# A change to a kernel

A Trainium2 kernel in raw Bass. Each change is traced through the code before it is run; then its result is given, and at the end why.

## The inputs

From the reference program:

~~~python
D_MODEL = 1024
BATCH = 1
SEQ = 512
DEPTH = 2
CTX_LEN = 256
GRID_W = 64
Q_BLOCK = 128
RET_CHUNK = 128
ROPE_BASE = 10000.0
NORM_EPS = 1e-6
N_MOD = 6
RET_HEADS = 4
RET_DK = 128
RET_DV = 256
RET_DECAY_START = 5.0
RET_BWD_OFFSET = 0.5
MLA_HEADS = 8
MLA_Q_RANK = 256
MLA_KV_RANK = 256
MLA_NOPE = 64
MLA_ROPE = 32
MLA_V = 128
GQA_HEADS = 8
GQA_KV_HEADS = 2
GQA_HD = 128
FFN_HIDDEN = ((8 * D_MODEL + 3 * 256 - 1) // (3 * 256)) * 256
RET_W = RET_HEADS * RET_DV
MLA_W = MLA_HEADS * MLA_V
GQA_W = GQA_HEADS * GQA_HD
N_BRANCH = 3
IN_SIZES = (
    RET_HEADS * RET_DK,
    RET_HEADS * RET_DK,
    RET_W,
    RET_W,
    MLA_Q_RANK,
    MLA_KV_RANK,
    MLA_ROPE,
    GQA_W,
    GQA_KV_HEADS * GQA_HD,
    GQA_KV_HEADS * GQA_HD,
    N_BRANCH * D_MODEL,
)
IN_DIM = sum(IN_SIZES)
kernel_name = 'hybrid_ret_mla_gqa_dit_trunk'
_drawn_inputs = setup_inputs
def setup_inputs(seed: int = 0) -> dict:
    key = jax.random.key(seed)
    ks = jax.random.split(key, 22)
    f32 = jnp.float32
    D = D_MODEL
    def normal(k, shape, s=1.0):
        return jax.random.normal(k, shape, f32) * s
    def dense(k, shape, fan_in, gain=1.0):
        return jax.random.normal(k, shape, f32) * (gain * fan_in ** -0.5)
    def norm_gain(k, shape):
        return 1.0 + 0.02 * jax.random.normal(k, shape, f32)
    return {
        'x': normal(ks[0], (BATCH, SEQ, D)),
        'c': normal(ks[1], (BATCH, D)),
        'ctx': normal(ks[2], (BATCH, CTX_LEN, D)),
        'c_ctx': normal(ks[3], (D,)),
        'w_mod': dense(ks[4], (DEPTH, D, N_MOD * D), D, 0.5),
        'b_mod': normal(ks[5], (DEPTH, N_MOD * D), 0.02),
        'g_mix': norm_gain(ks[6], (DEPTH, D)),
        'w_in': dense(ks[7], (DEPTH, D, IN_DIM), D),
        'g_mla_q': norm_gain(ks[8], (DEPTH, MLA_Q_RANK)),
        'g_mla_kv': norm_gain(ks[9], (DEPTH, MLA_KV_RANK)),
        'w_mla_qb': dense(ks[10], (DEPTH, MLA_Q_RANK, MLA_HEADS * (MLA_NOPE + MLA_ROPE)), MLA_Q_RANK),
        'w_mla_kvb': dense(ks[11], (DEPTH, MLA_KV_RANK, MLA_HEADS * (MLA_NOPE + MLA_V)), MLA_KV_RANK),
        'g_gqa_q': norm_gain(ks[12], (DEPTH, GQA_HD)),
        'g_gqa_k': norm_gain(ks[13], (DEPTH, GQA_HD)),
        'w_ret_o': dense(ks[14], (DEPTH, RET_W, D), RET_W),
        'w_mla_o': dense(ks[15], (DEPTH, MLA_W, D), MLA_W),
        'w_gqa_o': dense(ks[16], (DEPTH, GQA_W, D), GQA_W),
        'w_out': dense(ks[17], (DEPTH, D, D), D),
        'g_ffn': norm_gain(ks[18], (DEPTH, D)),
        'w_ffn_in': dense(ks[19], (DEPTH, D, 2 * FFN_HIDDEN), D),
        'w_ffn_out': dense(ks[20], (DEPTH, FFN_HIDDEN, D), FFN_HIDDEN),
        'g_final': norm_gain(ks[21], (D,)),
    }
def setup_inputs(seed=0):
    import zlib
    import numpy as np
    out = dict(_drawn_inputs(seed))
    spreads = {}
    factors = {'g_mix': 8.0,
     'g_mla_q': 8.0,
     'g_mla_kv': 8.0,
     'w_mla_qb': 2.944,
     'g_gqa_q': 8.0,
     'g_gqa_k': 8.0,
     'g_ffn': 6.684,
     'g_final': 2.743}
    for name, (base, spread) in spreads.items():
        noise = np.random.default_rng([zlib.crc32(name.encode()), seed]).standard_normal(out[name].shape)
        drawn = base * np.exp(spread * noise) if base else spread * noise
        out[name] = jnp.asarray(drawn.astype(out[name].dtype))
    for name, factor in factors.items():
        out[name] = (out[name] * factor).astype(out[name].dtype)
    return out
~~~

## The kernel

This version passes the check below. Parts that the changes do not touch are left out, as marked.

~~~python
from contextlib import ExitStack
import numpy as np
import concourse.bass as bass
from concourse import mybir
F32 = mybir.dt.float32
F32R = mybir.dt.float32r
ALU = mybir.AluOpType
ACT = mybir.ActivationFunctionType
AX = mybir.AxisListType
P = 128
D = 1024
LAT = 512
# ... lines 13 to 15 left out
KT = D // P
# ... lines 17 to 31 left out
CH = KT * P
# ... lines 33 to 77 left out
    def phase(kind, layer, turns, per, once=(), **args):
# ... lines 79 to 82 left out
    for layer in range(DEPTH):
        full = layer < DEPTH - 1
        nt = TOK if full else LAT
# ... lines 86 to 147 left out
    for n, (ph, after) in enumerate(zip(phases, phases[1:])):
# ... lines 149 to 160 left out
    def v(self, name, k=0):
        per = self.per.get(name, 0)
        at = self.base.get(name, 0) + k
        return at + self.i * per if per else at
# ... lines 165 to 172 left out
        self.at, self.ka, self.nq, self.first = at, ka, nq, first
    def v(self, name, m):
        n = self.nq // 2 if name[0] == "y" else self.nq
        return self.at.v(name, self.ka * n + m + 1 + (0 if self.first else LAG.get(name, 0)))
# ... lines 177 to 198 left out
def build(nc, a):
    ctx = ExitStack()
    with ctx:
        def sb(name, shape, dt=F32):
            return ctx.enter_context(nc.sbuf_tensor(name, shape, dt))
        sems = {}
        def sem(name):
            if name not in sems:
                sems[name] = ctx.enter_context(nc.semaphore(name))
            return sems[name]
        at = (nc.sbuf_base + 31) // 32 * 32
# ... lines 210 to 213 left out
        at = (nc.sbuf_base + 31) // 32 * 32
# ... lines 215 to 217 left out
        raw = sb("raw", [P, 2, CH])
# ... lines 219 to 221 left out
        at = (nc.sbuf_base + 31) // 32 * 32
        vraw = nc.alloc_sbuf_tensor_at("vraw", [P, 2, TOK], F32, offset=at)
        q2h, q2l = sb("q2h", [P, TOK], F32R), sb("q2l", [P, TOK], F32R)
        at = (nc.sbuf_base + 31) // 32 * 32
# ... lines 226 to 229 left out
        at = (nc.sbuf_base + 31) // 32 * 32
# ... lines 231 to 233 left out
        at = (nc.sbuf_base + 31) // 32 * 32
# ... lines 235 to 239 left out
        prob_f = prob[:, :, :].rearrange("p a b -> p (a b)")
        vraw_f = vraw[:, :, :].rearrange("p a b -> p (a b)")
        def rows_of(ph):
            x0 = 2 * TOK if ph["kind"] == "merge" else 0
            return vraw_f[:, 0:CH] if ph["kind"] == "merge" and not ph["begun"] else mraw[:, :], prob_f[:, x0:x0 + CH]
# ... lines 245 to 250 left out
        sel = sb("sel", [P, 2])
# ... lines 252 to 258 left out
        ps = ctx.enter_context(nc.psum_tensor("ps", [P, 8 * LAT], F32))
        BANK = LAT
# ... lines 261 to 267 left out
        def pair(slot):
            return ps[:, 2 * BANK * slot:2 * BANK * slot + TOK]
        AUX = 2
        TRANS = 2 * BANK
        SCORES = (4 * BANK, 6 * BANK)
        OUTS = SCORES[1] + TOK
        QSUM = SCORES[0] + TOK
        def early(t, s):
            j = 2 * t + s
            return early_y[:, j, :] if j < 12 else early_v[:, j - 12, :] if j < 15 else early_p[:, :]
        def by_tile(v, t):
            return v.rearrange("p (s t) u -> p s t u", t=KT)[:, :, t, :]
        ROW = 5 * BANK
        FOLD = (6 * BANK, 7 * BANK)
# ... lines 282 to 287 left out
        def held(j):
            return gheld[bass.ds(j, 1)].rearrange("a p n -> (a p) n")
        def spilled(j):
            return gspill[bass.ds(j, 1)].rearrange("a p n -> (a p) n")
        xspill = nc.dram_tensor("xspill", (D, TOK), F32, kind="Internal").ap()
        block = ctx.enter_context(nc.Block())
        @block.sync
# ... lines 295 to 303 stand in the diff
                for s in range(2):
                    sp.wait_ge(sem("w_lo"), 2 * i + (s - 1))
                    src = a["stream"][bass.ds(2 * i + s, 1)].rearrange("a p n -> (a p) n")
                    sp.dma_start(raw[:, s, :], src).then_inc(sem(f"raw_in{s}"), 16)
            sp.wait_ge(sem("out_done"), 16 * KT)
        @block.scalar
        def _(act):
            def split(at, k):
                s = at.slot(k)
                act.wait_ge(sem(f"raw_in{s}"), at.half(k) * 16)
                used = at.v("chunk", k - 1)
                if not isinstance(used, int) or used > 0:
                    act.wait_ge(sem("product"), used)
                act.activation(wh[:, s, :], raw[:, s, :], ACT.Copy).then_inc(sem("w_hi"), 1)
            def plain(at, kc, slot, dst, rows=P, nt=TOK):
                act.wait_ge(sem("product"), at.v("chunk", kc + 1))
                act.activation(dst[0:rows, 0:nt], pair(slot)[0:rows, 0:nt], ACT.Copy).then_inc(sem("e_hi"), 1)
# ... lines 321 to 324 left out
            def roped(at, kc, kv, kf, slot, dst, rows, r0, nt, scale=1.0, before=lambda: None):
                act.wait_ge(sem("product"), at.v("chunk", kc + 1))
                act.wait_ge(sem("v_lo"), at.v("v_lo", kv))
                act.activation(tmp[0:rows, 0, 0:nt], pair(slot)[0:rows, 0:nt], ACT.Copy,
# ... lines 329 to 331 left out
                act.activation(dst[r0:rows, 0:nt], tmp[r0:rows, 0, 0:nt], ACT.Copy).then_inc(sem("v_hi"), 1)
# ... lines 333 to 337 left out
            def attend(at, ka, nt, scale, home, fill=lambda n: None, first=False, last=False):
                c = Tiles(at, ka, nt // P, first)
                for n in range(c.steps(last)):
                    m = n - 2
                    if c.has(m):
                        st = c.span(m)
                        act.wait_ge(sem("t_ready"), c.v("t_ready", m))
                        act.activation(pth[:, 0:st, (m % 2) * P:(m % 2) * P + P],
                                       ps[:, TRANS:TRANS + st * P].rearrange("p (s q) -> p s q", q=P),
                                       ACT.Copy).then_inc(sem("t_hi"), 1)
                    if n < c.nq:
# ... lines 349 to 354 left out
                        act.activation(prob[:, c.prob(n), 0:w], ps[:, s0:s0 + w], ACT.Exp, bias=nm[:, n:n + 1],
# ... lines 356 to 359 left out
            def y_hi(c, b, home):
                col = 2 * P * (b % (c.nq // 2))
                act.wait_ge(sem("y_ready"), c.v("y_ready", b))
                act.activation(yh[:, bass.ds(home(b), 1), col:col + 2 * P], ps[:, OUTS:OUTS + 2 * P],
                               ACT.Copy).then_inc(sem("y_hi"), 1)
            def spill(at, kc, f, kg, nt, full, slot, held_at, skip):
                act.wait_ge(sem("product"), at.v("chunk", kc + 1))
# ... lines 367 to 369 left out
                row = spilled(at.v("g_row", kg - skip)) if held_at is None else held(held_at)
                if full:
                    stage, row, value = prob[:, 3, 0:nt], row[:, 0:nt], pair(slot)[:, 0:nt]
                else:
                    a = nt // (TOK - LAT)
                    stage = side[:, 0:a, LAT:TOK]
                    row = row[:, 0:nt].rearrange("p (a n) -> p a n", a=a)
                    value = pair(slot)[:, 0:nt].rearrange("p (a n) -> p a n", a=a)
                act.activation(stage, value, ACT.Copy).then_inc(sem(f"free{slot}"), 1)
                act.wait_ge(sem(f"free{slot}"), at.v(f"free{slot}", f + 1))
                act.dma_start(row, stage).then_inc(sem("g_out"), 16)
            def mla_head(at, c0, f0, kp, kg, par, nt, raws=MLA_RAWS, query=True, held_at=None, skip=0):
                q, pieces, k, v = mla_steps(nt // P, raws)
                ck = c0 + 1 + raws
                widths = (nt, TOK) if held_at is None else (nt, nt)
                qslot = 0 if held_at is None else 1
                def fill(n):
                    if query and n == q and held_at is None:
                        split(at, c0 + 1)
                    if query and n == q:
                        act.wait_ge(sem("product"), at.v("chunk", c0 + 1))
                        act.wait_ge(sem("v_lo"), at.v("v_lo", kp))
                        act.activation(tmp[:, 0, 0:nt], pair(qslot)[:, 0:nt], ACT.Copy).then_inc(sem(f"free{qslot}"), 1)
                    for j, steps in enumerate(pieces):
                        if n == steps[0] and not (qslot and j == 0):
                            split(at, c0 + query + j + 1)
                        if n == steps[-1]:
                            spill(at, c0 + query + j, f0 + query + j if held_at is None else j, kg + j,
                                  widths[j], nt > LAT, j if qslot else 0,
                                  None if held_at is None else held_at + j, skip)
                    if query and n == q + 2:
                        act.wait_ge(sem("v_full"), at.v("v_full", kp + 1))
                        act.activation(queries[par][0][:, 0:nt], tmp[:, 0, 0:nt], ACT.Copy).then_inc(sem("v_hi"), 1)
                    if query and n == k:
                        act.wait_ge(sem("k_ready"), at.v("k_ready", kp + 1))
                        act.activation(keys[par][0][0:MLA_NOPE, :], pair(0)[0:MLA_NOPE, :], ACT.Copy).then_inc(
# ... lines 406 to 411 left out
            def gqa_query(at, c0, f0, kq, kg, par, nt, layer, raws=GQA_RAWS, query=True, held_at=None, skip=0):
                col = layer * G_LAYER + 2 * KT + 2 * RKT
                qs, pieces = gqa_steps(nt // P, raws, held_at is not None)
                def fill(n):
                    if query and n == 0 and held_at is None:
                        split(at, c0 + 1)
                    for j, steps in enumerate(pieces):
                        if n == steps[0]:
                            split(at, c0 + query + j + 1)
                    if query and n == qs[-1]:
                        act.wait_ge(sem("product"), at.v("chunk", c0 + 1))
                        act.wait_ge(sem("v_lo"), at.v("v_lo", kq))
                        act.activation(tmp[:, 0, 0:nt], pair(0)[:, 0:nt], ACT.Copy, scale=gains[:, col:col + 1])
                        act.activation(tmp[:, 2, 0:nt], pair(0)[:, 0:nt], ACT.Square).then_inc(sem("free0"), 1)
                    if query and n == gqa_stat(nt // P):
                        act.wait_ge(sem("v_stat"), at.v("v_stat", kq + 1))
                        act.activation(qsc[:, par, 0:nt // P], ps[:, QSUM:QSUM + nt // P], ACT.Sqrt,
                                       bias=eps[:, :], scale=1.0 / GQA_HD).then_inc(sem("v_std"), 1)
                    if query and n == gqa_stat(nt // P) + 1:
                        act.wait_ge(sem("v_full"), at.v("v_full", kq + 1))
                        act.activation(queries[par][0][:, 0:nt], tmp[:, 0, 0:nt], ACT.Copy).then_inc(
                            sem("v_hi"), 1)
                    for j, steps in enumerate(pieces):
                        if n == steps[-1]:
                            spill(at, c0 + query + j, f0 + query + j if held_at is None else j, kg + j,
# ... lines 437 to 445 left out
            def mod_row(at, km):
                act.wait_ge(sem("m_prod"), at.v("m_prod", km + 1))
                act.activation(tmp[:, 2, (km % 2) * P:(km % 2 + 1) * P], ps[:, ROW:ROW + P],
                               ACT.Copy).then_inc(sem("m_row"), 1)
            def root(at, n, dst, src):
                if at.v("chunk") < NCHUNK:
# ... lines 452 to 455 left out
            def norm_hi(at, t, layer, gi, nt):
                act.wait_ge(sem("n_t1"), at.v("n_t1", t + 1))
                for u, (r0, r1) in enumerate(ranges(nt)):
                    ins = act.activation(hh[:, t, r0:r1], tmp[:, t % 2, r0:r1], ACT.Identity,
                                         bias=mods[:, layer, 3 * gi * KT + t, u:u + 1])
                ins.then_inc(sem("n_hi"), 1)
# ... lines 462 to 472 left out
            for dst, name in ((gains[:, :], "gains"), (bmod[:, :, :], "bmod"),
                              (ident[:, :], "ident"), (sel[:, :], "sel")):
# ... lines 475 to 480 left out
            for ph in PHASES:
                kind, layer, at, end = ph["kind"], ph["layer"], At(ph), At(ph, end=True)
                nt, turns = ph.get("nt"), ph["turns"]
                if kind == "start":
                    for t in range(KT):
                        act.wait_ge(sem(f"x_first{t}"), 16)
                        if t >= 3:
# ... lines 488 to 504 stand in the diff
                    gi = 0 if ph["first"] else 1
                    if layer and ph["first"]:
                        for t in range(KT):
                            act.dma_start(xspill[t * P:(t + 1) * P, :], xz[:, t, :]).then_inc(sem("x_out"), 16)
                    act.wait_ge(sem("mod"), at.v("mod"))
                    for t in range(KT):
                        norm_hi(at, t, layer, gi, nt)
                elif kind == "mla_in":
# ... lines 513 to 515 left out
                    for j, (nt_j, which) in enumerate(((TOK if layer < DEPTH - 1 else LAT, 0), (TOK, 1))):
                        for k in range(RKT):
                            if j + k:
                                split(at, 2 * j + k + 1)
                            act.wait_ge(sem("product"), at.v("chunk", 2 * j + k + 1))
# ... lines 521 to 524 left out
                            act.activation(tmp[:, k, 0:nt_j], pair(k)[:, 0:nt_j], ACT.Copy)
# ... lines 526 to 532 left out
                        for k in range(RKT):
                            act.wait_ge(sem("v_norm"), at.v("v_norm", 2 * j + k + 1))
                            act.activation(ranks[:, which, 0, k, 0:nt_j], tmp[:, k, 0:nt_j],
                                           ACT.Copy).then_inc(sem("v_hi"), 1)
# ... lines 537 to 540 left out
                    act.activation(k2h[MLA_NOPE:P, :], tmp[MLA_NOPE:P, 0, :], ACT.Copy).then_inc(
# ... lines 542 to 562 left out
                elif kind == "gqa_in":
                    act.wait_ge(sem("free1"), at.v("free1"))
                    act.dma_start(rope[:, :, :], a["rope"][0]).then_inc(sem("tab_in"), 16)
                    for j in range(GQA_KV):
                        if j == 0:
                            split(at, 1)
                        act.wait_ge(sem("product"), at.v("chunk", 2 * j + 1))
                        act.wait_ge(sem("v_lo"), at.v("v_lo", j))
                        act.activation(tmp[:, 0, :], pair(0)[:, :], ACT.Copy)
                        act.activation(tmp[:, 1, :], pair(0)[:, :], ACT.Square).then_inc(sem("free0"), 1)
                        split(at, 2 * j + 2)
                        act.wait_ge(sem("product"), at.v("chunk", 2 * j + 2))
                        act.activation(prob[:, 0, :], pair(1)[:, :], ACT.Copy).then_inc(sem("free1"), 1)
# ... lines 576 to 578 left out
                        act.activation(vh[:, j, :], pair(1)[:, :], ACT.Copy).then_inc(sem("vt_hi"), 1)
                        act.wait_ge(sem("v_full"), at.v("v_full", j + 1))
                        act.activation(keys[j][0][:, :], tmp[:, 0, :], ACT.Copy).then_inc(sem("v_hi"), 1)
# ... lines 582 to 607 left out
                elif kind == "ret":
                    act.wait_ge(sem("free1"), at.v("free1"))
                    split(at, 1)
                    def turn(i, h, last=False):
# ... lines 612 to 615 left out
                        act.wait_ge(sem("product"), t.v("chunk", 1))
                        act.activation(tmp[:, 0, 0:nt], pair(0)[:, 0:nt], ACT.Copy).then_inc(sem("free0"), 1)
# ... lines 618 to 623 left out
                        act.activation(vh_f[:, :], ps[:, 5 * BANK:8 * BANK], ACT.Copy).then_inc(sem("vt_hi"), 1)
                        act.wait_ge(sem("v_full"), t.v("v_full", 1))
                        act.activation(qh[:, 0:nt], tmp[:, 0, 0:nt], ACT.Copy).then_inc(sem("v_hi"), 1)
# ... lines 627 to 629 left out
                        act.wait_ge(sem("product"), t.v("chunk", 3))
                        act.activation(tmp[:, 1, 0:nt], pair(0)[:, 0:nt], ACT.Silu).then_inc(sem("free0"), 1)
                        units = 8 if nt > LAT else 6
                        for u in range(units):
# ... lines 634 to 637 left out
                            act.activation(pth_f[:, (u % 3) * LAT:(u % 3) * LAT + w], prob[:, u % 3, 0:w],
                                           ACT.Copy).then_inc(sem("rs_hi"), 1)
# ... lines 640 to 654 left out
                        for e in range(2):
                            act.wait_ge(sem("v_full"), t.v("v_full", 3 + e))
                            act.activation(yh[:, bass.ds(4 * i + (2 * h + e), 1), 0:nt], prob[:, e, 0:nt],
                                           ACT.Copy).then_inc(sem("v_hi"), 1)
# ... lines 659 to 663 left out
                elif kind == "z":
                    first_load(ph["out"])
                    act.wait_ge(sem("mg_add"), at.v("mg_add"))
                    for t in range(KT + 2):
                        if t < KT:
                            act.activation(yh[:, t, 0:nt], xz[:, t, 0:nt], ACT.Copy).then_inc(sem("z_hi"), 1)
# ... lines 670 to 699 left out
                elif kind == "ffn":
                    first_load(ph["out"])
                    def turn(i, paired=False):
                        t = At(ph, i)
                        for k in range(2):
                            if not paired or k:
                                split(t, 2 * k + 1)
                            act.wait_ge(sem("product"), t.v("chunk", 2 * k + 1))
# ... lines 708 to 711 left out
                            act.activation(yh[:, bass.ds(2 * i + k, 1), 0:nt], prob[:, k, 0:nt],
                                           ACT.Copy).then_inc(sem("f_hi"), 1)
# ... lines 714 to 723 left out
        def _(dve):
            def split(at, k):
                s = at.slot(k)
                dve.wait_ge(sem("w_hi"), at.v("chunk", k + 1))
                dve.tensor_tensor(wl[:, s, :], raw[:, s, :], wh[:, s, :].bitcast(F32), ALU.subtract).then_inc(
                    sem("w_lo"), 1)
# ... lines 730 to 745 left out
            def attend(at, ka, nt, scale, home, fill=lambda n: None, first=False, last=False):
                c = Tiles(at, ka, nt // P, first)
                for n in range(c.steps(last)):
                    if n < c.nq:
# ... lines 750 to 752 left out
                        dve.tensor_reduce(mx[:, n:n + 1], ps[:, s0:s0 + w], AX.X, ALU.max).then_inc(
# ... lines 754 to 763 left out
                    if c.has(m):
                        st = c.span(m)
                        cols = slice((m % 2) * P, (m % 2) * P + P)
                        dve.wait_ge(sem("t_hi"), c.v("t_hi", m))
                        dve.tensor_tensor(ptl[:, 0:st, cols],
                                          ps[:, TRANS:TRANS + st * P].rearrange("p (s q) -> p s q", q=P),
                                          pth[:, 0:st, cols].bitcast(F32), ALU.subtract).then_inc(sem("t_lo"), 1)
# ... lines 771 to 773 left out
            def y_lo(c, b, home):
                dve.wait_ge(sem("y_hi"), c.v("y_hi", b))
                col = 2 * P * (b % (c.nq // 2))
                cols = slice(col, col + 2 * P)
                dve.tensor_tensor(yl[:, bass.ds(home(b), 1), cols], ps[:, OUTS:OUTS + 2 * P].unsqueeze(1),
                                  yh[:, bass.ds(home(b), 1), cols].bitcast(F32),
# ... lines 780 to 783 left out
            def sine(at, kp, r0):
                mid = (r0 + P) // 2
                for src, dst in ((slice(r0, mid), slice(mid, P)), (slice(mid, P), slice(r0, mid))):
# ... lines 787 to 798 left out
            def mla_head(at, c0, f0, kp, kg, par, nt, raws=MLA_RAWS, query=True, alone=False):
                q, pieces, k, v = mla_steps(nt // P, raws)
                qslot = 1 if alone else 0
                def fill(n):
                    if query and n == q and not alone:
                        split(at, c0 + 1)
# ... lines 805 to 808 left out
                    for j, steps in enumerate(pieces):
                        if n == steps[0] and not (qslot and j == 0):
                            split(at, c0 + query + j + 1)
# ... lines 812 to 815 left out
                    if query and n == v - 1:
                        split(at, c0 + raws + 2)
# ... lines 818 to 820 left out
            def gqa_query(at, c0, f0, kq, kg, par, nt, raws=GQA_RAWS, query=True, alone=False):
                nq = nt // P
                qs, pieces = gqa_steps(nq, raws, alone)
                def fill(n):
                    if query and n == 0 and not alone:
                        split(at, c0 + 1)
                    for j, steps in enumerate(pieces):
                        if n == steps[0]:
                            split(at, c0 + query + j + 1)
# ... lines 830 to 848 left out
            def mod_add(at, km, layer, j):
                dve.wait_ge(sem("m_fold"), at.v("m_fold", km + 1))
                dve.tensor_tensor(mods[:, layer, bass.ds(j, 1), :], ps[:, FOLD[km % 2]:FOLD[km % 2] + 2].unsqueeze(1),
                                  bmod[:, layer, bass.ds(j, 1)].unsqueeze(2).to_broadcast([P, 1, 2]),
                                  ALU.add).then_inc(sem("m_add"), 1)
            def spread(at, nt):
                if at.v("chunk") < NCHUNK:
# ... lines 856 to 873 left out
            def norm_lo(at, m, layer, gi, nt):
                dve.wait_ge(sem("n_hi"), at.v("n_hi", m + 1))
                for u, (r0, r1) in enumerate(ranges(nt)):
                    ins = dve.scalar_tensor_tensor(
                        out=hl[:, m, r0:r1], in0=tmp[:, m % 2, r0:r1],
                        scalar=mods[:, layer, 3 * gi * KT + m, u:u + 1],
                        in1=hh[:, m, r0:r1].bitcast(F32), op0=ALU.add, op1=ALU.subtract)
                ins.then_inc(sem("n_lo"), 1)
# ... lines 882 to 887 left out
            for ph in PHASES:
# ... lines 889 to 891 left out
                if kind == "start":
                    for t in range(1, KT):
                        dve.wait_ge(sem("sq"), at.v("sq", t + 1))
                        if t > 1:
                            dve.wait_ge(sem("sq_add"), at.v("sq_add", t - 1))
                        dve.tensor_tensor(prob[:, 3, 0:nt], prob[:, 3, 0:nt], tmp[:, t % 2, 0:nt], ALU.add).then_inc(
                            sem("sq_add"), 1)
# ... lines 899 to 906 stand in the diff
                                              ps[:, 7 * BANK:7 * BANK + 4].rearrange("p (s u) -> p s u", u=2),
                                              by_tile(bmod[:, 0, 0:EARLY].unsqueeze(2).to_broadcast([P, EARLY, 2]), t),
                                              ALU.add).then_inc(sem("m_add"), 1)
                            dve.wait_ge(sem("m_add"), at.v("m_add", t + 1))
                            dve.scalar_tensor_tensor(
                                out=gm[:, 0, t:t + 1, :], in0=mods[:, 0, KT + t:KT + t + 1, :], scalar=1.0,
                                in1=gains[:, g0 + t:g0 + t + 1].unsqueeze(2).to_broadcast([P, 1, 2]),
# ... lines 914 to 919 stand in the diff
                        dve.scalar_tensor_tensor(
                            out=gm[:, j, :, :], in0=mods[:, layer, (3 * j + 1) * KT:(3 * j + 2) * KT, :], scalar=1.0,
                            in1=gains[:, g0 + j * KT:g0 + (j + 1) * KT].unsqueeze(2).to_broadcast([P, KT, 2]),
                            op0=ALU.add, op1=ALU.mult).then_inc(sem("mod"), 1)
                        dve.wait_ge(sem("mod"), at.v("mod", n + 1))
                elif kind == "summed":
                    spread(at, nt)
                elif kind == "norm":
                    gi = 0 if ph["first"] else 1
                    for t in range(KT + 1):
                        if t < KT:
                            norm_scale(at, t, gi, nt)
                        if t >= 1:
                            norm_lo(at, t - 1, layer, gi, nt)
                elif kind == "mla_in":
# ... lines 935 to 959 left out
                    rows = slice(MLA_NOPE, P)
# ... lines 961 to 1001 left out
                elif kind == "merge":
                    with dve.Fori(0, turns) as i:
                        t = At(ph, i)
                        for k in range(2):
                            split(t, k + 1)
                            dve.wait_ge(sem("g_sig"), t.v("g_sig", k + 1))
                            dve.wait_ge(sem("product"), t.v("chunk", k + 1))
# ... lines 1009 to 1018 left out
                elif kind == "ret":
                    split(at, 1)
                    def turn(i, h, last=False):
# ... lines 1022 to 1025 left out
                        dve.tensor_tensor(vl_f[:, :], ps[:, 5 * BANK:8 * BANK], vh_f[:, :].bitcast(F32),
# ... lines 1027 to 1070 left out
                elif kind == "out":
                    dve.wait_ge(sem("m_add"), at.v("m_add"))
# ... lines 1073 to 1076 left out
                    def turn(i, last=False):
                        t = At(ph, i)
                        for k in range(2):
# ... lines 1080 to 1083 left out
                            dve.wait_ge(sem("product"), t.v("chunk", k + 1))
# ... lines 1085 to 1101 left out
                elif kind == "ffn":
                    def turn(i, paired=False):
                        t = At(ph, i)
                        for k in range(2):
# ... lines 1106 to 1109 left out
                            dve.wait_ge(sem("product"), t.v("chunk", 2 * k + 2))
# ... lines 1111 to 1124 left out
        def _(pool):
# ... lines 1126 to 1139 left out
            pool.memset(mark[:, 3:4], 0.0).then_inc(sem("m_add"), 1)
            for ph in PHASES:
                kind, layer, at = ph["kind"], ph["layer"], At(ph)
                nt, turns = ph.get("nt"), ph["turns"]
                if kind == "zero":
                    pool.wait_ge(sem("product"), at.v("chunk"))
# ... lines 1146 to 1165 left out
                elif kind == "ret":
                    units = 8 if nt > LAT else 6
                    with pool.Fori(0, turns) as i:
                        for h in range(2):
                            t = half_turn(ph, i, h)
                            for u in range(units):
                                w = LAT if u < 6 else CTX
                                pool.wait_ge(sem("rs_hi"), t.v("rs_hi", u + 1))
                                cols = slice((u % 3) * LAT, (u % 3) * LAT + w)
# ... lines 1175 to 1185 left out
        def _(pe):
# ... lines 1187 to 1191 left out
            def project(at, kc, slot, kfree, mov, kts, nt, cut, rows=P, kt0=0, ktn=None, done=True, piece=False, late={}):
# ... lines 1193 to 1195 left out
                pe.wait_ge(sem("w_lo"), at.v("chunk", kc + 1))
# ... lines 1197 to 1211 left out
            def pair_tile(at, kt, nt, since=0):
                pe.wait_ge(sem("n_lo"), at.v("n_lo", kt + 1 + since))
                for slot, g in ((0, kt), (1, kt - 1)) + (((1, kt),) if kt == KT - 1 else ()):
                    if g < 0:
                        continue
                    s = at.slot(slot)
                    outs = [(pair(slot)[:, r0:r1], (r0, r1)) for r0, r1 in ranges(nt)]
                    ins = three(outs, [w[:, s, whole(g)] for w in (wh, wl)],
                                [lambda c, x=x: x(g, c) for x in H], g == 0, g == KT - 1)
                    if g == KT - 1:
                        ins.then_inc(sem("product"), 1)
            def project_pair(at, nt):
# ... lines 1224 to 1226 left out
                pe.wait_ge(sem("w_lo"), at.v("chunk", 2))
# ... lines 1228 to 1232 left out
            whole = lambda kt: slice(kt * P, (kt + 1) * P)
# ... lines 1234 to 1239 left out
            def attend(at, ka, par, nt, fill=lambda n: None, std=None, first=False, last=False):
                c = Tiles(at, ka, nt // P, first)
                for n in range(c.steps(last)):
                    if n < c.nq:
# ... lines 1244 to 1251 left out
                        outs = [(ps[:, o:o + x[1] - x[0]], x) for o, x in spans]
# ... lines 1253 to 1256 left out
                    if c.has(m):
# ... lines 1258 to 1260 left out
                        for s in range(c.span(m)):
                            ins = pe.transpose(ps[:, TRANS + s * P:TRANS + (s + 1) * P],
# ... lines 1263 to 1269 left out
            def values(c, n, vpar):
# ... lines 1271 to 1277 left out
                for s in range(st):
                    ins = three([(ps[:, OUTS:OUTS + 2 * P], None)],
# ... lines 1280 to 1282 left out
            def strip(col, kt, x):
                r0 = kt % NSTRIP * STRIP
                return pe.matmul(ps[r0:r0 + STRIP, col:col + P], csil[:, kt, :], x, start=kt < NSTRIP,
                                 stop=kt >= KT - NSTRIP)
            def mod_row(at, km, ph):
                pe.wait_ge(sem(f"m_in{km % 2}"), at.v(f"m_in{km % 2}", km // 2 + 1) * 16)
                for kt in range(KT):
                    ins = strip(ROW, kt, rows_of(ph)[km % 2][:, whole(kt)])
                ins.then_inc(sem("m_prod"), 1)
            def mod_fold(at, km):
                pe.wait_ge(sem("m_row"), at.v("m_row", km + 1))
                pe.wait_ge(sem("m_add"), at.v("m_add", km - 1))
                pe.matmul(ps[:, FOLD[km % 2]:FOLD[km % 2] + 2], tmp[:, 2, (km % 2) * P:(km % 2 + 1) * P],
                          sel[:, :], start=True, stop=True).then_inc(sem("m_fold"), 1)
            def gate(at, kc, f, steps, n, nt, slot=0):
                if n in steps:
                    j, w = steps.index(n), KT // len(steps)
                    project(at, kc, slot, None if j else f, H, w, nt, whole, kt0=j * w, ktn=KT,
                            done=j == len(steps) - 1)
            def mla_head(at, c0, f0, kp, nt, raws=MLA_RAWS, query=True, alone=False):
                q, pieces, k, v = mla_steps(nt // P, raws)
                ck, fk = c0 + 1 + raws, f0 + (1 if alone else 1 + raws)
                s = at.slot(ck)
                widths = (nt, nt if alone else TOK)
                def fill(n):
                    if query and n == q:
                        project(at, c0, 1 if alone else 0, f0, R[0], RKT, nt, whole)
                    for j, steps in enumerate(pieces):
                        gate(at, c0 + query + j, j if alone else f0 + query + j, steps, n, widths[j], j if alone else 0)
                    if query and n == k:
# ... lines 1313 to 1315 left out
                        pe.wait_ge(sem("w_lo"), at.v("chunk", ck + 1))
                        for kt in range(RKT):
                            ins = three([(pair(0)[0:MLA_NOPE, r0:r1], (r0, r1)) for r0, r1 in ranges(TOK)],
                                        [w[:, s, kt * 256:kt * 256 + MLA_NOPE] for w in (wh, wl)],
                                        [lambda c, x=x: x(kt, c) for x in R[1]], kt == 0, kt == RKT - 1)
                        ins.then_inc(sem("k_ready"), 1)
                    if query and n == v:
                        pe.wait_ge(sem("free0"), at.v("free0", fk + 1))
                        for tt in range(TOK // P):
                            for kt in range(RKT):
                                ins = three([(pair(0)[:, tt * P:(tt + 1) * P], None)],
                                            [x(kt, (tt * P, (tt + 1) * P)) for x in R[1]],
                                            [lambda c, w=w: w[:, s, kt * 256 + 64:kt * 256 + 192] for w in (wh, wl)],
                                            kt == 0, kt == RKT - 1)
                        ins.then_inc(sem("product"), 1)
                return fill
            def gqa_query(at, c0, f0, kq, nt, raws=GQA_RAWS, query=True, alone=False):
                qs, pieces = gqa_steps(nt // P, raws, alone)
                def raw(n):
                    for j, steps in enumerate(pieces):
                        if alone and n == steps[0] and j == 0:
                            pe.wait_ge(sem("vt_lo"), at.v("vt_lo"))
                        gate(at, c0 + query + j, j if alone else f0 + query + j, steps, n, nt, 1 - j if alone else 0)
                def fill(n):
                    if query:
                        gate(at, c0, f0, qs, n, nt)
                    if alone and n == 1:
                        raw(n)
                    if query and n == gqa_stat(nt // P):
                        pe.wait_ge(sem("free0"), at.v("free0", f0 + 1))
                        for j in range(nt // P):
                            ins = pe.matmul(ps[:, QSUM + j:QSUM + j + 1], tmp[:, 2, j * P:(j + 1) * P],
                                            ones[:, 0:1], start=True, stop=True)
                        ins.then_inc(sem("v_stat"), 1)
                    if not alone or n != 1:
                        raw(n)
                return fill
            def heads(ph):
                if ph["kind"].startswith("mla"):
                    return lambda *p, **o: mla_head(*p, ph["nt"], **o)
                return lambda *p, **o: gqa_query(*p, ph["nt"], **o)
            pe.wait_ge(sem("c_silu"), 1)
            pe.wait_ge(sem("const_in"), 16 * NCONST)
            pe.wait_ge(sem("ones_set"), 1)
            for ph in PHASES:
# ... lines 1361 to 1392 stand in the diff
                        for j in range(nt // P):
                            ins = pe.matmul(pair(AUX)[:, j:j + 1], x[:, j * P:(j + 1) * P], ones[:, 0:1],
                                            start=n + j == 0, stop=n == 1 and j == nt // P - 1)
                    ins.then_inc(sem("sq_used"), 1)
                    spread(at, nt)
                elif kind == "mla_in":
                    for j, nt_j in enumerate((TOK if layer < DEPTH - 1 else LAT, TOK)):
                        if j == 0 and layer:
                            project_pair(at, nt_j)
                        for k in range(RKT if j else 0):
                            project(at, 2 * j + k, k, j, H, KT, nt_j, whole)
# ... lines 1404 to 1406 left out
                    project(at, 4, 0, 2, H, KT // 2, TOK, whole, ktn=KT, piece=True)
                    project(at, 5, 0, None, H, KT // 2, TOK, whole, kt0=KT // 2, ktn=KT, piece=True)
# ... lines 1409 to 1428 left out
                elif kind in ("mla_last", "gqa_last"):
                    pe.wait_ge(sem("v_lo"), at.v("v_lo"))
                    raw_fill = heads(ph)(at, 0, 0, 0, query=False)
                    def fill(n):
                        raw_fill(n)
                        for kt in range(2 * (n - nt // P), min(2 * (n - nt // P) + 2, ph["merge"]["begun"])):
                            if kt >= 0:
                                project(At(ph["merge"]), 0, 0, None if kt else 0, Y, 1, nt, whole, kt0=kt, ktn=KT,
                                        done=False)
                    attend(at, 0, 1, nt, fill, last=True)
                elif kind == "gqa_in":
                    for j in range(GQA_KV):
                        project(at, 2 * j, 0, j, H, KT, TOK, whole)
                        if j:
                            pe.wait_ge(sem("vt_lo"), at.v("vt_lo", j))
                        project(at, 2 * j + 1, 1, j, H, KT, TOK, whole)
                        pe.wait_ge(sem("free0"), at.v("free0", j + 1))
                        if j == 0:
                            pe.wait_ge(sem("m_add"), at.v("m_add"))
# ... lines 1448 to 1453 left out
                elif kind == "merge":
                    late = ({KT - 1: ("y_lo", at.v("y_lo"))} if ph["begun"] else
                            {KT - 2 + e: ("v_lo", at.v("v_lo", e - 1)) for e in range(2)})
                    def turn(i, begun=0, late={}):
                        t = At(ph, i)
                        for k in range(2):
                            for r in range(2):
                                kt0 = max(r * KT // 2, 0 if k else begun)
                                if kt0 < (r + 1) * KT // 2:
                                    project(t, k, k, None if kt0 else 0, Y, (r + 1) * KT // 2 - kt0, nt, whole, kt0=kt0,
# ... lines 1464 to 1480 left out
                elif kind == "ret":
                    units = 8 if nt > LAT else 6
                    def turn(t):
                        project(t, 0, 0, 0, H, KT, nt, whole)
                        pe.wait_ge(sem("v_std"), t.v("v_std"))
                        pe.wait_ge(sem("m_add"), at.v("m_add"))
                        pe.wait_ge(sem("rv_in"), t.v("rv_in", 2) * 16)
                        for tt in range(TOK // P):
                            for e in range(2):
                                c0 = 5 * BANK + (2 * tt + e) * P
                                ins = pe.transpose(ps[:, c0:c0 + P], vraw[:, e, tt * P:(tt + 1) * P], ident[:, :])
                        ins.then_inc(sem("vt"), 1)
                        project(t, 1, 1, 0, H, KT, TOK, whole)
                        project(t, 2, 0, 1, H, KT, nt, whole)
# ... lines 1495 to 1497 left out
                        def score(u):
# ... lines 1499 to 1502 left out
                            three([(ps[:, (4 + u % 3) * BANK:(4 + u % 3) * BANK + r1 - r0], (r0, r1))],
# ... lines 1504 to 1591 left out
def stream_of(w):
    out = np.zeros((NCHUNK, P, CH), np.float32)
    n = 0
    def put(m, at=0, step=P):
        nonlocal n
        kt, cols = m.shape[0] // P, m.shape[1]
# ... lines 1598 to 1602 left out
        for h, cols in enumerate(halves(m.shape[1] - lead)):
# ... lines 1604 to 1606 left out
    for layer in range(DEPTH):
# ... lines 1608 to 1694 left out
~~~

## The check

Each version is built for the chip and then run in the instruction-level simulator with its race detector on. The run must end, and the outputs must be finite and agree with the reference within bounds. A version can fail by a data race, a semaphore race, a deadlock, NaN or inf, wrong values, a read of memory that it has not written, or a refusal by the build. The simulator fills memory that was never written with NaN and refuses most reads of bytes that still belong to an earlier tile.

## Change 1, to the kernel above

~~~diff
--- before.py
+++ after.py
@@ -295,9 +295,10 @@
         def _(sp):
             for t in range(KT):
                 sp.dma_start(xz[:, t, :], a["xT"][t * P:(t + 1) * P, :]).then_inc(sem(f"x_first{t}"), 16)
-            for s in range(2):
-                sp.dma_start(raw[:, s, :], a["stream"][s]).then_inc(sem(f"raw_in{s}"), 16)
             for t in range(KT):
+                if t == 2:
+                    for s in range(2):
+                        sp.dma_start(raw[:, s, :], a["stream"][s]).then_inc(sem(f"raw_in{s}"), 16)
                 for s in range(2):
                     sp.dma_start(early(t, s), a["wmod"][s * KT + t]).then_inc(sem(f"early{t}"), 16)
             with sp.Fori(1, NCHUNK // 2) as i:
@@ -488,17 +489,21 @@
                             act.wait_ge(sem("sq_add"), at.v("sq_add", t - 2))
                         act.activation(tmp[:, t % 2, 0:nt] if t else prob[:, 3, 0:nt], xz[:, t, 0:nt],
                                        ACT.Square).then_inc(sem("sq"), 1)
+                    def row_out(t):
+                        cols = slice(t % 2 * 2 * P, (t % 2 + 1) * 2 * P)
+                        act.wait_ge(sem("m_prod"), at.v("m_prod", t + 1))
+                        if t >= 2:
+                            act.wait_ge(sem("m_fold"), at.v("m_fold", t - 1))
+                        act.activation(prob_f[:, cols], ps[:, 6 * BANK:6 * BANK + 2 * P],
+                                       ACT.Copy).then_inc(sem("m_row"), 1)
+                    row_out(0)
                     split(at, 0)
+                    row_out(1)
                     root(at, 1, rt[:, 0:nt // P], pair(AUX)[:, 0:nt // P])
-                    for t in range(KT + 1):
-                        if t >= 1:
-                            norm_hi(at, t - 1, layer, 0, nt)
-                        if t < KT:
-                            act.wait_ge(sem("m_prod"), at.v("m_prod", t + 1))
-                            if t >= 2:
-                                act.wait_ge(sem("m_fold"), at.v("m_fold", t - 1))
-                            act.activation(prob_f[:, t % 2 * 2 * P:(t % 2 + 1) * 2 * P],
-                                           ps[:, 6 * BANK:6 * BANK + 2 * P], ACT.Copy).then_inc(sem("m_row"), 1)
+                    for t in range(KT):
+                        norm_hi(at, t, layer, 0, nt)
+                        if t + 2 < KT:
+                            row_out(t + 2)
                 elif kind == "summed":
                     root(at, 1, rt[:, 0:nt // P], pair(AUX)[:, 0:nt // P])
                 elif kind == "norm":
@@ -899,8 +904,6 @@
                     split(at, 0)
                     spread(at, nt)
                     for t in range(KT + 1):
-                        if t >= 1:
-                            norm_lo(at, t - 1, layer, 0, nt)
                         if t < KT:
                             dve.wait_ge(sem("m_fold"), at.v("m_fold", t + 1))
                             dve.tensor_tensor(by_tile(mods[:, 0, 0:EARLY, :], t),
@@ -914,6 +917,8 @@
                                 op0=ALU.add, op1=ALU.mult).then_inc(sem("mod"), 1)
                             dve.wait_ge(sem("mod"), at.v("mod", t + 1))
                             norm_scale(at, t, 0, nt)
+                        if t >= 1:
+                            norm_lo(at, t - 1, layer, 0, nt)
                 elif kind == "mods":
                     dve.wait_ge(sem("m_add"), at.v("m_add"))
                     for n, j in enumerate(ph["gains"]):
@@ -1361,32 +1366,41 @@
                 kind, layer, at = ph["kind"], ph["layer"], At(ph)
                 nt, turns = ph.get("nt"), ph["turns"]
                 if kind == "start":
+                    def row(t):
+                        pe.wait_ge(sem(f"early{t}"), 32)
+                        if t:
+                            pe.wait_ge(sem("m_row"), at.v("m_row", t))
+                        for s in range(2):
+                            for kt in range(KT):
+                                ins = strip(6 * BANK + s * P, kt, early(t, s)[:, whole(kt)])
+                        ins.then_inc(sem("m_prod"), 1)
+                    def fold(t):
+                        pe.wait_ge(sem("m_row"), at.v("m_row", t + 1))
+                        if t:
+                            pe.wait_ge(sem("m_add"), at.v("m_add", t))
+                        for s in range(2):
+                            r0, c0 = (t % 2 * 2 + s) * P, 7 * BANK + 2 * s
+                            ins = pe.matmul(ps[:, c0:c0 + 2], prob_f[:, r0:r0 + P], sel[:, :], start=True, stop=True)
+                        ins.then_inc(sem("m_fold"), 1)
+                    row(0)
+                    row(1)
                     pe.wait_ge(sem("sq_add"), at.v("sq_add", KT - 1))
                     for j in range(nt // P):
                         ins = pe.matmul(pair(AUX)[:, j:j + 1], prob[:, 3, j * P:(j + 1) * P], ones[:, 0:1], start=True,
                                         stop=True)
                     ins.then_inc(sem("sq_used"), 1)
+                    fold(0)
                     spread(at, nt)
-                    pe.wait_ge(sem("w_lo"), at.v("chunk", 2))
-                    for t in range(KT + 2):
-                        if t < KT:
-                            pe.wait_ge(sem(f"early{t}"), 32)
-                            if t:
-                                pe.wait_ge(sem("m_row"), at.v("m_row", t))
-                            for s in range(2):
-                                for kt in range(KT):
-                                    ins = strip(6 * BANK + s * P, kt, early(t, s)[:, whole(kt)])
-                            ins.then_inc(sem("m_prod"), 1)
-                        if t >= 2:
-                            pair_tile(at, t - 2, nt)
-                        if t < KT:
-                            pe.wait_ge(sem("m_row"), at.v("m_row", t + 1))
-                            pe.wait_ge(sem("m_add"), at.v("m_add", t))
-                            for s in range(2):
-                                r0 = (t % 2 * 2 + s) * P
-                                ins = pe.matmul(ps[:, 7 * BANK + 2 * s:7 * BANK + 2 * s + 2], prob_f[:, r0:r0 + P],
-                                                sel[:, :], start=True, stop=True)
-                            ins.then_inc(sem("m_fold"), 1)
+                    for t in range(KT):
+                        if t + 2 < KT:
+                            row(t + 2)
+                        if t == 1:
+                            pe.wait_ge(sem("w_lo"), at.v("chunk", 2))
+                        if t >= 1:
+                            pair_tile(at, t - 1, nt)
+                        if t + 1 < KT:
+                            fold(t + 1)
+                    pair_tile(at, KT - 1, nt)
                 elif kind == "summed":
                     for n, (x, name) in enumerate(((prob[:, 3, :], "o_acc"), (tmp[:, 1, :], "o_sq"))):
                         pe.wait_ge(sem(name), at.v(name))
~~~

### Trace

1. The hunks in order.
 - SP: the two `raw` loads (`raw_in0`, `raw_in1`) move behind the early tiles of t = 0 and 1.
 - Scalar "start": `row_out(0)`, `row_out(1)` (bank 6 to `prob_f[:, 0:512]`, `m_prod`/`m_fold`/`m_row`) move ahead of `root`, and the loop becomes `norm_hi(t)`, `row_out(t + 2)`.
 - Vector "start": `norm_lo(t - 1)` moves behind `norm_scale(t)`, touching `tmp`, `hl`, `n_lo`.
 - Tensor "start": `row`, `fold` become functions. Rows run two ahead, `fold` one ahead of the norm, `pair_tile` lags by one. `row(0)`, `row(1)`, `fold(0)` precede `spread`. The `m_add` wait goes for t = 0, and the `w_lo` wait moves to t == 1.

2. SP. `sp.dma_start(raw[:, s, :], a["stream"][s]).then_inc(sem(f"raw_in{s}"), 16)` still runs once per s, when t is 2. Each load has its own semaphore, so no reader depends on issue order among these DMAs. No SP wait precedes them. The next `raw` writes follow in `Fori(1, ...)` behind `w_lo >= 2i + s - 1`: values 1 and 2 at i = 1, so slot 0 waits for its first split and slot 1 for the second. Early tiles keep 32 per `early{t}`. Closed.

3. Does the new start-up deadlock? Values are relative to the phase base.
 - PE `row(0)`: `early0 >= 32`, gives m_prod 1. `row(1)`: m_row 1.
 - Act finishes its squares, which need only `x_first` and `sq_add`, then `row_out(0)`: m_prod 1, gives m_row 1. `split(0)` needs `raw_in0`, with nothing behind it to block. `row_out(1)`: m_prod 2, gives m_row 2. Then `root`.
 - PE waits `sq_add` KT - 1 = 7, from a Vector loop fed by the squares alone, writes AUX, gives `sq_used`, runs `fold(0)` on m_row 1 (m_fold 1), enters `spread`.
 - Vector `split(0)` needs w_hi 1, given before `row_out(1)`. Its `spread` then has Act's `root`.
 Nothing in this prefix waits on a later item. The bodies of `root` and `spread` are partly left out, but their relative order across the three engines is unchanged.

4. First trips. PE t=0: `row(2)` needs m_row 2, gives m_prod 3; `fold(1)` needs m_row 2 and m_add 1, gives m_fold 2. Vector t=0: m_fold 1, m_add 1, mod 1, `norm_scale(0)`, n_t1 1. Act: `norm_hi(0)`, n_hi 1, then `row_out(2)`: m_prod 3, m_fold 1, m_row 3. PE t=1: `row(3)` on m_row 3, then `w_lo` chunk 2, then `pair_tile(0)` on n_lo 1. Vector gives n_lo 1 only after `norm_scale(1)`, which wants m_fold 2; `fold(1)` already ran. Then `fold(2)` wants m_row 3 and m_add 2, both reachable.

5. Middle and end. PE t=4: `row(6)` needs m_row 6, from `row_out(5)` after `norm_hi(3)` (n_t1 4, Vector t=3 after m_fold 4, given at PE t=2). `pair_tile(3)` needs n_lo 4 from Vector t=4, after m_fold 5, given by `fold(4)` at PE t=3. `row_out(5)` needs m_prod 6 from `row(5)` at PE t=3. PE t=6: `fold(7)`, m_fold 8. PE t=7: `pair_tile(6)` on n_lo 7 from Vector t=7. The final `pair_tile(7)` needs n_lo 8 from Vector t=8, which needs n_hi 8 from `norm_hi(7)`. Act's last is `row_out(7)` at t=5. Eight increments each of m_prod, m_row, m_fold, as before. No cycle.

6. Could the first `w_lo` wait come too late for `wh`/`wl`? The only weight reads here are in `pair_tile`, first at t=1, directly behind `pe.wait_ge(sem("w_lo"), at.v("chunk", 2))`. Closed.

7. Bank 6. `row(t)` overwrites what Act reads, and `row(2)` waits for m_row 2, so after `row_out(1)` is complete. Semaphores ride on the engine instructions. The s=1 strips start in the same bank after the s=0 groups are finished; clearing written-bits does not clear data, per the Trainium skill's PSUM page. Closed.

8. Bank 7. `fold(t)` for t >= 1 waits m_add t, so Vector has read fold t-1. `fold(0)` has no predecessor there in this phase. AUX (columns 2048 to 2815, banks 4 and 5) is disjoint from banks 6 and 7, and `pair_tile` uses banks 0 to 3.

9. `prob_f` slots. `row_out(2)` writes columns 0:256 behind m_fold 1, so `fold(0)` has read them; `row_out(7)` waits m_fold 6, `fold(5)`. The square sum is `prob[:, 3, :]`, outside columns 0:512. Does `spread` stage anything in `prob[:, 0]`? The row from `row_out(1)` now sits in 256:512 across it until `fold(1)`. The body of `spread` is left out, so this stays unsettled; no printed line shows an overlap.

10. `tmp` reuse. `norm_scale(2)` writes `tmp[:, 0]` after `norm_lo(0)` read it at Vector t=1. `norm_hi(0)` precedes n_hi 1, which `norm_lo(0)` waited for. This is the order of the "norm" branch: `norm_scale(at, t, gi, nt)` then `norm_lo(at, t - 1, layer, gi, nt)`. A hidden wait inside `norm_scale` asking for n_lo t would hang both branches, so it can ask at most for t-1. The bias `mods[:, 0, t]` comes from m_add t+1, which Vector waits for before n_t1. Closed.

11. The dropped m_add wait. Pool also does `pool.memset(mark[:, 3:4], 0.0).then_inc(sem("m_add"), 1)`. If the base is 1, old `fold(0)` waited for that increment and new `fold(0)` does not, so Pool's and Vector's first increments are unordered. Can a wait be met by the wrong set? The first remaining waits ask for base + 1 = 2. Vector's second increment follows its own wait `at.v("m_add", t + 1)` for 2, so value 2 needs both Pool's and Vector's first; neither can be replaced. The base and Pool's earlier lines are left out. A residual semaphore risk stays, but the printed values are unambiguous under that base.

12. First reads before writes. `csil` is covered by `c_silu`, `sel` by `const_in`, both before the PE phase loop. `row(0)` follows `early0 >= 32`. Operands and engines are unchanged in kind: Act reads PSUM, PE writes it, so nothing new for the build to refuse.

13. Weighing. Every printed wait chain closes. The riskiest new access is the row held in `prob_f[:, 256:512]` across `spread`; its reuse is guarded by `act.wait_ge(sem("m_fold"), at.v("m_fold", t - 1))` and its read by `pe.wait_ge(sem("m_row"), at.v("m_row", t + 1))`. The unseen `spread` staging (a race) and the m_add ordering (a semaphore race) are the remaining doubts. The forecast is a pass.

Verdict before the run: it passes the check (chance of passing: 70 in 100).

### Result

The version passed the check. It also gave the right result on a Trainium2 chip.

## Why change 1 passed

A near version failed with a data race:

~~~text
PsumBankConflict: PSUM bank conflict (core 0): PE WRITE(ps) and the earlier Activation READ(ps) both use PSUM bank 6, partitions 0-31, and nothing orders them: the earlier instruction is Activation instruction #15 and engine PE is only synchronized with Activation instructions through #6.
Prior Instruction I-149 : ACT Activation wait:S[m_prod]>=1 out=[dt.float32@prob_set:[[3072, 128], [1, 256]]] in=[dt.float32@ps_set+3072:[[4096, 128], [1, 256]], 0, 1, 0] func=ActivationFunctionType.Copy  update:S[m_row]++1
[cut]
~~~

From that version to this one (the hunks that bear on the fault; 3 others are left out):

~~~diff
--- before.py
+++ after.py
@@ -495,5 +495,5 @@
                         if t >= 2:
                             act.wait_ge(sem("m_fold"), at.v("m_fold", t - 1))
-                        act.activation(prob_f[:, cols], ps[:, 6 * BANK:7 * BANK][:, cols],
+                        act.activation(prob_f[:, cols], ps[:, 6 * BANK:6 * BANK + 2 * P],
                                        ACT.Copy).then_inc(sem("m_row"), 1)
                     row_out(0)
@@ -1369,16 +1369,16 @@
                     def row(t):
                         pe.wait_ge(sem(f"early{t}"), 32)
-                        if t >= 2:
-                            pe.wait_ge(sem("m_row"), at.v("m_row", t - 1))
+                        if t:
+                            pe.wait_ge(sem("m_row"), at.v("m_row", t))
                         for s in range(2):
                             for kt in range(KT):
-                                ins = strip(6 * BANK + (t % 2 * 2 + s) * P, kt, early(t, s)[:, whole(kt)])
+                                ins = strip(6 * BANK + s * P, kt, early(t, s)[:, whole(kt)])
                         ins.then_inc(sem("m_prod"), 1)
                     def fold(t):
                         pe.wait_ge(sem("m_row"), at.v("m_row", t + 1))
-                        if t >= 2:
-                            pe.wait_ge(sem("m_add"), at.v("m_add", t - 1))
+                        if t:
+                            pe.wait_ge(sem("m_add"), at.v("m_add", t))
                         for s in range(2):
-                            r0, c0 = (t % 2 * 2 + s) * P, 7 * BANK + t % 2 * 4 + 2 * s
+                            r0, c0 = (t % 2 * 2 + s) * P, 7 * BANK + 2 * s
                             ins = pe.matmul(ps[:, c0:c0 + 2], prob_f[:, r0:r0 + P], sel[:, :], start=True, stop=True)
                         ins.then_inc(sem("m_fold"), 1)
~~~

The easiest place to break was PSUM bank 6. Rows now run two ahead of the norm, so PE reaches `row(1)` while Activation may still be reading row 0. `row(t)` keeps `pe.wait_ge(sem("m_row"), at.v("m_row", t))`. `row(1)` therefore waits for the increment on `row_out(0)`, and `row(2)` for the one on `row_out(1)`. In the start phase PE never writes bank 6 during an Activation read.

The near version made that wait `if t >= 2` with `at.v("m_row", t - 1)`, and gave odd rows other columns: `6 * BANK + (t % 2 * 2 + s) * P`. The message names an Activation read at `ps_set+3072` with `wait:S[m_prod]>=1`. 3072 is 6 × 512, so this is `row_out(0)`. The PE writer is not named. It is likely `row(1)`, which would write columns 256 to 511 of the same bank after waiting only for its early tiles, not for that read.

The deciding rule is in the message and in the Trainium skill's PSUM page: ordering is owed per bank and 32-partition quadrant, and disjoint columns do not help. The near version also split bank 7 by columns (`7 * BANK + t % 2 * 4`) and loosened the `m_add` wait. That could give the same conflict between PE and Vector (not run on its own). This version waits for `m_add` t before each later `fold`.

The trace in hindsight. The forecast was right. Step 7 decided it, with step 3 supplying the wait of `row(1)` on m_row 1 and step 8 covering bank 7. Step 9 (what `spread` stages in `prob`), step 10 (waits inside `norm_scale`) and step 11 (the base of `m_add`) rested on left-out lines. The pass settles all three for the checker: no race on `prob_f[:, 256:512]`, no hang, no semaphore race on `m_add`. Step 7 closed bank 6 rightly, but did not say that separate columns within the bank would give no protection, which is what the near version's run shows.

To carry over. When PE rows are moved ahead of the engine that evacuates them, check that each PE write waits for the last other-engine read of the same PSUM bank and quadrant. Double-buffering by columns inside one bank does not replace that wait.
